# A change to a kernel

A Trainium2 kernel in raw Bass. Each change is traced through the code before it is run; then its result is given, and at the end why.

## The inputs

From the reference program:

~~~python
D_MODEL = 1024
BATCH = 1
SEQ = 1024
DEPTH = 1
D_MIX = D_MODEL
D_PLE = 256
DA = D_MIX // 2
HA = 4
DA_V = DA // HA
DA_QK = DA_V // 2
DB = D_MIX - DA
HB = 16
DB_H = DB // HB
D_IN = 3 * DA + 3 * DB
GRID_W = 64
WIN_R = 8
WIN_C = 16
Q_COLS = 16
K_COLS = 32
ROPE_THETA = 10000.0
EPS = 1e-6
Q_BLOCK = 128
NEG = -1e30
N_GROUPS = 4
EXPERTS_PER_GROUP = 8
N_EXPERTS = N_GROUPS * EXPERTS_PER_GROUP
TOP_K = 2
D_EXPERT = 512
MOE_BLOCK = 128
DEPTH_2 = 2
CHUNK = 64
D_MIX_2 = D_MODEL
D_RET = D_MIX_2 // 2
D_SB = D_MIX_2 - D_RET
RET_HEADS = 4
RET_HEAD_DIM = D_RET // RET_HEADS
SB_HEADS = 8
SB_HEAD_DIM = D_SB // SB_HEADS
ROPE_BASE = 10000.0
ADA_SCALE = 0.2
SPLIT_SIZES = [D_RET] * 4 + [D_SB] * 4
D_IN_2 = sum(SPLIT_SIZES)
_drawn_inputs = setup_inputs
def setup_inputs(seed=0):
    out = dict(first_inputs(seed))
    for name, value in second_inputs(seed + 1).items():
        if name != "x":
            out[name + "_2"] = value
    return out
def setup_inputs(seed=0):
    import zlib
    import numpy as np
    out = dict(_drawn_inputs(seed))
    spreads = {}
    factors = {'g_qa': 2.821,
     'g_ka': 2.707,
     'lam_q1': 2.734,
     'lam_k2': 6.045,
     'g_sub': 3.097,
     'g_qb': 8.0,
     'g_kb': 8.0,
     'rpb': 3.646,
     'g_ffn': 2.7,
     'g_plg': 8.0,
     'g_ple': 6.71,
     'norm_g_2': 8.0,
     'b_ada_2': 4.494,
     'final_g_2': 2.797}
    for name, (base, spread) in spreads.items():
        noise = np.random.default_rng([zlib.crc32(name.encode()), seed]).standard_normal(out[name].shape)
        drawn = base * np.exp(spread * noise) if base else spread * noise
        out[name] = __import__('jax').numpy.asarray(drawn.astype(out[name].dtype))
    for name, factor in factors.items():
        out[name] = (out[name] * factor).astype(out[name].dtype)
    return out
~~~

## The kernel

This version passes the check below. Parts that the changes do not touch are left out, as marked.

~~~python
import concourse.bass as bass
import numpy as np
from concourse import mybir
from contextlib import ExitStack
F = mybir.dt.float32
R = mybir.dt.float32r
BF = mybir.dt.bfloat16
I32 = mybir.dt.int32
ACT = mybir.ActivationFunctionType
ALU = mybir.AluOpType
X = mybir.AxisListType.X
P = 128
SEQ = 1024
DM = 1024
NT = SEQ // P
KT = DM // P
CH = 512
EPS = 1e-6
BIG = 1e30
class Scope:
    def __init__(self, nc, tag, stack):
        self.nc, self.tag, self.stack = nc, tag, stack
# ... lines 23 to 27 left out
    def sb(self, name, shape, dt=F):
        return self.stack.enter_context(self.nc.sbuf_tensor(f"{self.tag}_{name}", shape, dt))
    def sem(self, name):
        self.handles.append(self.nc.alloc_semaphore(name=f"{self.tag}_{name}"))
        return self.handles[-1]
    def pool_sem(self, name):
        return self.nc.alloc_semaphore(name=f"{self.tag}_{name}")
    def sems(self, name, n):
        return [self.sem(f"{name}{i}") for i in range(n)]
    def pool_sems(self, name, n):
        return [self.pool_sem(f"{name}{i}") for i in range(n)]
    def block(self):
        return self.stack.enter_context(self.nc.Block())
def row_to_all(row, n):
    return row.rearrange("(a n) -> a n", a=1).to_broadcast([P, n])
# ... lines 43 to 50 stand in the diff
    head = head and [head[o] for o in order]
    head_gain = {c: head_gain[o] for c, o in enumerate(order) if head_gain and o in head_gain}
    norm = gain is not None
# ... lines 54 to 64 left out
    with ExitStack() as stack:
        s = Scope(nc, tag, stack)
        x = k.x
        xh = s.sb("xh", [P, KT, SEQ], R)
        xl = s.sb("xl", [P, KT, SEQ], R)
# ... lines 70 to 76 stand in the diff
        raw_loaded, stored, extra_loaded = (s.sems(n, 2) for n in ("raw_loaded", "stored", "extra_loaded"))
        rows_loaded, consts_loaded = s.sem("rows_loaded"), s.sem("consts_loaded")
        early_loads = k.early_loads + (opening is not None)
        x_ss, x_ms, x_sd, x_rs, x_scaled, x_ready, x_turned, x_hi, x_lo = (s.sem(n) for n in (
            "x_ss", "x_ms", "x_sd", "x_rs", "x_scaled", "x_ready", "x_turned", "x_hi", "x_lo"))
        w_hi, w_lo, product, out_ready = (s.sem(n) for n in ("w_hi", "w_lo", "product", "out_ready"))
        t_hi, t_lo = s.sem("t_hi"), s.sem("t_lo")
        rows, consts = [], []
# ... lines 85 to 119 left out
                gate_b = s.sb("gate", [P, DM])
# ... lines 121 to 134 left out
        def _(sp):
# ... lines 136 to 141 left out
            for to, of in consts:
                sp.dma_start(to, of).then_inc(consts_loaded, 16)
            sp.dma_start(raw[1][:], w_v[:, :, columns(1)]).then_inc(raw_loaded[1], 16)
            def load_extra(c, t, p):
                rows = bass.ds(t * P, P)
                sp.dma_start(rt[p][:], resid[rows, columns(c)]).then_inc(extra_loaded[p], 16)
                if times is not None:
                    sp.dma_start(tt[p][:], times[rows, columns(c)]).then_inc(extra_loaded[p], 16)
            def tile(c, t, p, ahead):
                sp.wait_ge(out_ready, c * NT + t + 1)
                sp.dma_start(dst[bass.ds(t * P, P), columns(c)], out[p][:]).then_inc(stored[p], 16)
                if extras and ahead is not None:
                    load_extra(*ahead, p)
            def save(t):
                sp.wait_ge(f_ready, t + 1)
                sp.dma_start(final[1][t * P:(t + 1) * P, :], fx[t % FB][:]).then_inc(f_saved[t % FB], 16)
            if extras:
# ... lines 159 to 164 stand in the diff
                    sp.dma_start(raw[c % 2][:], w_v[:, :, columns(c + 2)]).then_inc(raw_loaded[c % 2], 16)
                elif c + 2 == C and after is not None:
                    sp.wait_ge(w_lo, KT * (C - 1) - DONE)
                    load_early(sp, k, *after)
# ... lines 169 to 183 left out
            for p in range(2):
                sp.wait_ge(stored[p], 16 * stored_chunks * NT // 2)
# ... lines 186 to 192 stand in the diff
                    pool.wait_ge(x_turned, 2 * j + p + 1)
                    pool.dma_start(x[p][:, 0:NK * P], src[bass.ds((2 * j + p + 2) * P, P), 0:NK * P]).then_inc(x_loaded[p], 16)
            if final is not None:
                pool.wait_ge(x_turned, NT)
                for t in range(NT):
                    pool.wait_ge(stored[t % 2], 16 * ((C - 1) * NT // 2 + t // 2 + 1))
                    if t >= FB:
                        pool.wait_ge(f_saved[t % FB], 16 * (t // FB))
                    pool.dma_start(fx[t % FB][:], dst[t * P:(t + 1) * P, :]).then_inc(f_loaded[t % FB], 16)
            if begin:
                pool.wait_ge(x_turned, NT)
                if norm:
                    pool.wait_ge(x_ready, NT)
                for to, row in zip(k.rows, begin):
                    pool.dma_start(to[:], row_to_all(row, DM)).then_inc(k.rows_begun, 16)
# ... lines 208 to 212 left out
        def _(act):
# ... lines 214 to 227 left out
            def take_turned(half):
                if turned is not None:
                    cols = slice(half * CH, (half + 1) * CH)
# ... lines 231 to 458 left out
        def _(pe):
            def turn(t):
# ... lines 461 to 468 stand in the diff
                    last = pe.transpose(psT[p][:, kt * P:(kt + 1) * P], x[p][:, kt * P:(kt + 1) * P], k.ident[:])
                last.then_inc(x_turned, 1)
# ... lines 471 to 514 left out
N_EXPERTS = N_GROUPS * PER_GROUP
# ... lines 516 to 520 left out
LAYERS = 2
D_PLE = 256
def router_phase(nc, k, src, gain, w_rg, w_re, consts, logit_fold, token_ids, p_src, w_ple, g_ple, ple, ahead_of_experts):
    NL = N_GROUPS + N_EXPERTS
    XB = NT
    KP = D_PLE // P
    rev, thresholds, block_no = consts[0:8], consts[8:8 + THRESHOLDS], consts[8 + THRESHOLDS:8 + THRESHOLDS + MAX_BLOCKS]
    with ExitStack() as stack:
# ... lines 529 to 533 left out
        HALF = P // 2
        w_group, w_expert, wr = s.sb("w_group", [P, KT, N_GROUPS]), s.sb("w_expert", [P, KT, N_EXPERTS]), s.sb("wr", [P, KT, HALF])
        halves, fold = [s.sb(f"halves{p}", [P, P]) for p in range(2)], s.sb("fold", [P, NL])
# ... lines 537 to 546 left out
        gmax, gsum, gate, kmax = (s.sb(n, [P, NT]) for n in ("gmax", "gsum", "gate", "kmax"))
# ... lines 548 to 557 left out
        blocks, upto, first = (s.sb(n, [P, N_EXPERTS]) for n in ("blocks", "upto", "first"))
# ... lines 559 to 575 left out
        x_loaded, x_stored = s.pool_sems("x_loaded", XB), s.pool_sems("x_stored", XB)
        gain_loaded, weights_loaded = s.sem("gain_loaded"), s.sem("weights_loaded")
        consts_loaded, cleared, spare_written = (s.sem(n) for n in ("consts_loaded", "cleared", "spare_written"))
        scattered, spare_h_written = s.pool_sem("scattered"), s.pool_sem("spare_h_written")
        x_ss, x_ms, x_sd, x_rs, x_ready, x_turned, x_out, logits = (s.sem(n) for n in (
            "x_ss", "x_ms", "x_sd", "x_rs", "x_ready", "x_turned", "x_out", "logits"))
# ... lines 582 to 852 left out
def expert_phase(nc, k, w1, w3, w2, h, after):
    HK = KT // 2
    YK = D_EXPERT // P
# ... lines 856 to 858 left out
    HM, YM = D_EXPERT // 4 * 3, DM // 4 * 3
    HQ, YQ = D_EXPERT // 4, DM // 4
    with ExitStack() as stack:
# ... lines 862 to 876 left out
        idx_loaded, row_loaded, gathered, stored = (s.pool_sem(n) for n in ("idx_loaded", "row_loaded", "gathered", "stored"))
        y_copied = s.sem("y_copied")
        h_used, y_used, x_turned, x_taken, silu_done, hid_ready, hid_turned, hid_taken, y_out = (s.sem(n) for n in (
            "h_used", "y_used", "x_turned", "x_taken", "silu_done", "hid_ready", "hid_turned", "hid_taken", "y_out"))
# ... lines 881 to 1019 left out
        def _(pe):
# ... lines 1021 to 1028 left out
            def up(n):
# ... lines 1030 to 1032 left out
                for j in range(4):
                    pe.wait_ge(h_loaded[j], 16 * (n + 1))
                    o = psH[j // 2]
                    for q in range(HK):
                        kt = (j % 2) * HK + q
                        first, end = kt == 0, kt == KT - 1
# ... lines 1039 to 1052 left out
            def down(n):
# ... lines 1054 to 1056 left out
                for j in range(2):
                    pe.wait_ge(y_loaded[j], 16 * (n + 1))
                    for i in range(HY):
                        q = j * HY + i
                        first, end = q == 0, q == YK - 1
                        for half in range(2):
                            cols = slice(0, CH) if half == 0 else slice(CH, YM)
# ... lines 1064 to 1077 left out
                down(n - 1)
                turn_hid(n)
# ... lines 1080 to 1086 stand in the diff
        qk_raw = [s.sb(f"raw{i}", [P, NT, DV]) for i in range(2)]
        v = [s.sb(f"v{b}", [P, NT, DV]) for b in range(2)]
        q_hi, q_lo, k_hi, k_lo = ([s.sb(f"{n}{b}", [P, SEQ], R) for b in range(2)] for n in ("q_hi", "q_lo", "k_hi", "k_lo"))
        TURN_AT = 2
# ... lines 1091 to 1107 left out
        consts_loaded, loaded = s.sem("consts_loaded"), s.sems("loaded", 3)
        turned, taken, lowered = s.sem("turned"), s.sem("taken"), s.sem("lowered")
# ... lines 1110 to 1112 left out
        did, dots_done, edots_done, ms_done, sd_done, final, stored = (s.sem(n) for n in (
# ... lines 1114 to 1116 left out
        rpb_sb = s.sb("rpb", [HB, OFFS * (2 * WIN_C - 1)])
        WB, GROUPS = 4, 4
        GP, SPAN = P // GROUPS, 3 * DM * LAYERS // HA
# ... lines 1120 to 1137 left out
        def _(sp):
# ... lines 1139 to 1142 left out
            def load(i, first):
                sp.dma_start((qk_raw[0], qk_raw[1], v[first[i] // DV % HA % 2])[i][:], proj[:, bass.ds(first[i], DV)].rearrange("(t p) d -> p t d", p=P)
                             ).then_inc(loaded[i], 16)
# ... lines 1146 to 1148 left out
            for to, row in list(zip(lam_b, lams)):
                sp.dma_start(to[:], row_to_all(row, DQK)).then_inc(consts_loaded, 16)
            sp.dma_start(gs[:], row_to_all(g_sub, DV)).then_inc(consts_loaded, 16)
# ... lines 1152 to 1154 left out
            for h in range(1, HA):
                first = [i * HA * DV + h * DV for i in range(3)]
                sp.wait_ge(turned, 4 * h)
# ... lines 1158 to 1163 left out
                    sp.wait_ge(pv_done, NT * (h - 1))
                load(2, first)
# ... lines 1166 to 1171 stand in the diff
            sp.wait_ge(stored, 16 * NT)
        @block.gpsimd
        def _(pool):
            lay_bias(pool, k, bias, rpb_sb, rpb, cleared, bias_laid)
            pool.memset(m_norm[:], 0.0).then_inc(norm_cleared, 1)
            pool.wait_ge(norm_cleared, 1)
            for g in range(GROUPS):
                part = slice(g * GP, (g + 1) * GP)
# ... lines 1180 to 1318 left out
        def _(dve):
# ... lines 1320 to 1354 left out
            def take_low(h, g):
                dve.wait_ge(taken, 4 * h + g + 1)
                cols = slice((g % 2) * CH, (g % 2 + 1) * CH)
# ... lines 1358 to 1395 left out
HB, DB_H, GRID, ROWS, WIN_R, WIN_C = 16, 32, 64, 16, 8, 16
OFFS = 2 * WIN_R - 1
PAIRS = HB // 2
QUADS = HB // 4
def lay_bias(pool, k, bias, rpb_sb, rpb, cleared, laid):
# ... lines 1401 to 1409 left out
    src = k.neg_rpb.rearrange("(p h) r w -> h p r w", h=2)
    def one(c, first, off):
        for h in range(2):
            pool.dma_start(k.bias_rows[bass.ds(c + h * GRID, 1), :, :, bass.ds(first, WIN_C)],
                           src[h:h + 1, :, :, bass.ds(off, WIN_C)]).then_inc(laid, 16)
    half = WIN_C // 2
    last = GRID - WIN_C
    with pool.Fori(0, half) as c:
        one(c, 0, WIN_C - 1 - c)
    with pool.Fori(half, last + half) as c:
        one(c, c - half, half - 1)
# ... lines 1421 to 1427 stand in the diff
        s = Scope(nc, "na", stack)
        STEPS, PIECES, TURN_AT = QUADS * ROWS, 8, 4
# ... lines 1430 to 1436 stand in the diff
        k_hi, k_lo = ([s.sb(f"{n}{i}", [P, SEQ], R) for i in range(2)] for n in ("k_hi", "k_lo"))
        sc = [[s.sb(f"sc{a}{b}", [P, CH]) for b in range(2)] for a in range(2)]
        e = [[s.sb(f"e{a}{b}", [P, CH]) for b in range(2)] for a in range(2)]
        eT = [s.sb(f"eT{b}", [P, CH]) for b in range(2)]
        spread = [s.sb(f"spread{a}", [P, QC]) for a in range(2)]
        inv_T = [s.sb(f"inv_T{a}", [P, GRID]) for a in range(2)]
# ... lines 1443 to 1456 stand in the diff
        multiplied, inverted, spread_done, factor_out, row_out = (s.sem(n) for n in (
            "multiplied", "inverted", "spread_done", "factor_out", "row_out"))
        block = s.block()
        def first_row(r):
# ... lines 1461 to 1468 stand in the diff
            def load_bias(q):
                sp.dma_start(bias[q % 2][:], k.bias_rows[:, 2 * q:2 * q + 2, :, :]).then_inc(bias_loaded[q % 2], 16)
            def load_v(q):
                own_v = slice(V0 + q * QC, V0 + (q + 1) * QC)
                sp.dma_start(v_even[q % 2][:], proj[:, own_v].rearrange("(t p) d -> p t d", p=P)).then_inc(v_loaded[q % 2], 16)
                sp.dma_start(v_odd[q % 2][:], proj[GRID:SEQ - GRID, own_v].rearrange("(t p) d -> p t d", p=P)
                             ).then_inc(v_loaded[q % 2], 16)
# ... lines 1476 to 1482 stand in the diff
                if q > 1:
                    sp.wait_ge(multiplied, ROWS * (q - 1))
# ... lines 1485 to 1490 stand in the diff
                pool.memset(part[:].bitcast(F), 0.0).then_inc(cleared, 1)
        @block.tensor
        def _(pe):
            def score(g):
# ... lines 1495 to 1498 left out
                if r == 0:
                    pe.wait_ge(lowered, PIECES * (q + 1))
                for i_pass, (qq, kk) in enumerate(((q_hi, k_hi), (q_lo, k_hi), (q_hi, k_lo))):
                    for b in range(2):
                        two = slice(b * 2 * DB_H, (b + 1) * 2 * DB_H)
                        last = pe.matmul(psS[b], qq[q % 2][two, r, 2 * b:2 * b + 2, :].rearrange("p h c -> p (h c)"),
                                         kk[q % 2][two, first_row(r) * GRID:first_row(r) * GRID + CH],
                                         start=(i_pass == 0), stop=(i_pass == 2))
# ... lines 1507 to 1520 stand in the diff
            score(1)
            for g in range(STEPS):
# ... lines 1523 to 1533 left out
                if r == 0:
                    pe.wait_ge(v_loaded[q % 2], 32 * (q // 2 + 1))
                pe.wait_ge(eT_ready, 2 * g + 2)
                for n in range(4):
                    row = first_row(r) + 2 * n
                    vv = (v_even if row % 2 == 0 else v_odd)[q % 2]
                    for h in range(4):
                        part = slice(h * DB_H, (h + 1) * DB_H)
# ... lines 1542 to 1548 left out
        def _(act):
            act.preload_act_table(ACT.Exp)
            def take_high(q, j):
# ... lines 1552 to 1558 left out
                for h in range(4):
                    part = slice(h * DB_H, (h + 1) * DB_H)
# ... lines 1561 to 1595 left out
        def _(dve):
# ... lines 1597 to 1625 left out
            def take_low(q, j):
                i, m = divmod(j, PIECES // 2)
                dve.wait_ge(taken, PIECES * q + j + 1)
                if i == 1:
                    cols = slice(m * PC, (m + 1) * PC)
                    dve.tensor_tensor(k_lo[q % 2][:, cols], psP[j % 2], k_hi[q % 2][:, cols].bitcast(F), ALU.subtract).then_inc(lowered, 1)
                    return
                for h in range(4):
                    part, rows = slice(h * DB_H, (h + 1) * DB_H), slice(m * PR, (m + 1) * PR)
                    last = dve.scalar_tensor_tensor(out=q_lo[q % 2][part, rows, h, :], in0=psP[j % 2][part, :].rearrange("p (r c) -> p r c", c=GRID),
                                                    scalar=-(DB_H ** -0.5), in1=q_hi[q % 2][part, rows, h, :].bitcast(F),
# ... lines 1637 to 1643 stand in the diff
            dve.wait_ge(bias_loaded[0], 16)
            dve.wait_ge(scored, 1)
# ... lines 1646 to 1650 left out
            for g in range(STEPS):
# ... lines 1652 to 1654 left out
                if g + 2 < STEPS:
                    dve.wait_ge(scored, g + 3)
                    if r == ROWS - 2:
                        dve.wait_ge(bias_loaded[(q + 1) % 2], 16 * ((q + 1) // 2 + 1))
# ... lines 1659 to 1663 left out
                    add_bias(g + 2)
                if q + 1 < QUADS and 0 <= r - TURN_AT - 1 < PIECES:
# ... lines 1666 to 1690 stand in the diff
            "stats_done", "moments_done", "ms_done", "rooted", "inverted", "shifted", "normed", "y_done"))
        PARTS = [(h, 0, NT) for h in range(HR - 1)] + [(HR - 1, 0, NT // 2), (HR - 1, NT // 2, NT)]
        block = s.block()
        def part(ap):
            return ap.rearrange("(t p) d -> p t d", p=P)
# ... lines 1696 to 1698 left out
        def _(sp):
            def load(h):
# ... lines 1701 to 1717 stand in the diff
            sp.wait_ge(stored, 16 * len(PARTS))
        @block.tensor
# ... lines 1720 to 1726 stand in the diff
                        for n in range(4):
                            last = pe.transpose(psT[b][:, n * P:(n + 1) * P], raw[h % 2][i][:, 4 * b + n, :], k.ident[:])
                        last.then_inc(turned, 1)
            def score(h):
# ... lines 1731 to 1738 left out
                if h == 0:
                    pe.wait_ge(v_loaded, 16)
# ... lines 1741 to 1768 left out
        def _(act):
            def take(h):
# ... lines 1771 to 1779 left out
                act.activation(kd[p][:], raw[p][1][:].rearrange("p t d -> p (t d)"), ACT.Copy, scale=k_dec[:, h:h + 1]).then_inc(kd_done, 1)
            def normalise(u, h, a, b):
# ... lines 1782 to 1787 left out
                for t in range(a, b):
                    last = act.activation(nrm[p][:, tile(t)], psX[p][:, tile(t)], ACT.Identity, scale=rs[p][:, t:t + 1],
# ... lines 1790 to 1796 stand in the diff
                if a == 0 and h + 2 < HR:
                    take(h + 2)
                normalise(u, h, a, b)
        @block.vector
        def _(dve):
            def decayed(h):
# ... lines 1803 to 1810 left out
                dve.tensor_tensor(tiles(qTd[p][:]), tiles(qT[p][:]), over_tiles(q_dec[:, h:h + 1, :], NT), ALU.mult).then_inc(qd_done, 1)
                for b in range(2):
                    cols = slice(b * CH, (b + 1) * CH)
# ... lines 1814 to 1842 left out
            def gated(u, h, a, b):
                p, ch = h % 2, slice(h * DR, (h + 1) * DR)
                dve.wait_ge(normed, u + 1)
# ... lines 1846 to 1852 stand in the diff
                moment(u, *part_)
                factors(u, *part_)
# ... lines 1855 to 1858 left out
                    gated(1, *PARTS[1])
                    decayed(3)
# ... lines 1861 to 1886 stand in the diff
            "hi0_done", "hi1_done", "lo_done", "summed", "carried", "weighed", "w_done", "product", "o_taken"))
        block = s_.block()
        def part(ap):
            return ap.rearrange("(t p) d -> p t d", p=P)
        def off(n):
            return max(P * UNITS[n][2] - CH * UNITS[n][1], 0)
        def cols(n):
            return slice(off(n), CH)
        def first(n):
# ... lines 1896 to 1902 left out
        def misc(n):
            pair, place = n // PER, n % PER
# ... lines 1905 to 1909 left out
        def wait_split_free(engine, n):
            if last(n):
                engine.wait_ge(summed, n + 1)
            else:
                engine.wait_ge(carried, carries_upto(n))
        @block.sync
        def _(sp):
            def load(pair):
# ... lines 1918 to 1930 stand in the diff
        @block.tensor
# ... lines 1932 to 1938 stand in the diff
            def score(n):
                pair, half, s = UNITS[n]
                p = pair % 2
                pe.wait_ge(lowered, 4 * (pair + 1))
# ... lines 1943 to 1967 left out
            def carry(n):
# ... lines 1969 to 1971 left out
                for i, part_ in enumerate((hi, lo)):
                    for a in range(2):
                        end = pe.matmul(psT[:, a, cols(n)], past_r[:], part_[n % 2][:, a, cols(n)], start=False, stop=(i == 1),
                                        skip_group_check=True)
                end.then_inc(carried, 1)
            def multiply(n):
# ... lines 1978 to 1984 stand in the diff
                    ch = (2 * pair + a) * DS
                    end = pe.matmul(psO[a * DS:(a + 1) * DS, cols(n)], v[:, s, ch:ch + DS], w[n % 2][:, a, cols(n)],
                                    start=first(n), stop=last(n), skip_group_check=True)
# ... lines 1988 to 2005 left out
        def _(act):
# ... lines 2007 to 2029 left out
            def high(n):
                if n < N:
# ... lines 2032 to 2034 left out
                    act.copy(hi[n % 2][:, 1, cols(n)], soft[n % 2][:, 1, cols(n)]).then_inc(hi1_done, 1)
            def weights(n):
                ap = w[n % 2][:, :, cols(n)]
                act.wait_ge(weighed, n + 1)
                act.activation(ap, ap, ACT.Exp).then_inc(w_done, 1)
            act.preload_act_table_set("natural_log_exp_and_others")
# ... lines 2041 to 2047 stand in the diff
            copy_z(0)
# ... lines 2049 to 2061 left out
        def _(dve):
            def lower(pair, group, bank):
# ... lines 2064 to 2067 left out
                to, of = ((k_lo, k_hi), (q_lo, q_hi))[group // 2]
# ... lines 2069 to 2095 left out
            def gate_o(i, n):
                pair, half = i // 2, 1 - i % 2
                dve.wait_ge(product, n + 1)
                own = k.gT[:, pair, half * CH:(half + 1) * CH]
# ... lines 2100 to 2120 left out
def build(nc, a, out):
    with ExitStack() as stack:
        k = Shared()
        k.ps = stack.enter_context(nc.psum_tensor("ps", [P, 8, CH], F))
        k.early, k.early_loads = stack.enter_context(nc.sbuf_tensor("early", [P, KT, CH], F)), 0
        k.early_loaded = stack.enter_context(nc.semaphore("early_loaded"))
        k.x = [stack.enter_context(nc.sbuf_tensor(f"x{p}", [P, DM], F)) for p in range(2)]
# ... lines 2128 to 2133 stand in the diff
        def scratch(name, shape, dt=F):
            return nc.dram_tensor(name, shape, dt).ap()
        k.tri_dram = a["triangle"]
# ... lines 2137 to 2140 left out
        proj, att, h3, h4, h5 = (scratch(n, [SEQ, w]) for n, w in (
            ("proj", 6 * CH), ("att", DM), ("h3", DM), ("h4", DM), ("h5", DM)))
        h1 = scratch("h1", [SEQ + P, DM])
        ple, proj2, y, mod = scratch("ple", [SEQ, DM]), scratch("proj2", [SEQ, 8 * CH]), scratch("y", [SEQ, DM]), scratch("mod", [LAYERS, 3, DM])
        x = a["x"][0]
        dense_phase(nc, k, "mix_in", x, a["w_in"][0], proj, ["normrope", "normrope", "copy", "norm", "norm", "copy"],
                    gain=a["g_mix"][0], rope=(a["cos_64"], a["sin_64"], DQK), head=[DQK, DQK, 0, DB_H, DB_H, 0],
# ... lines 2148 to 2158 stand in the diff
            for j in range(2):
                load_down(sp, k, a["w2"][0], slice(0, 1), j)
        experts = ExitStack()
        k.w_up = [experts.enter_context(nc.sbuf_tensor(f"w_up{j}", [P, KT // 2, CH], F)) for j in range(4)]
        k.w_down = [experts.enter_context(nc.sbuf_tensor(f"w_down{j}", [P, D_EXPERT // P // 2, DM], F)) for j in range(2)]
        k.up_loaded = [stack.enter_context(nc.semaphore(f"up_loaded{j}")) for j in range(4)]
        k.down_loaded = [stack.enter_context(nc.semaphore(f"down_loaded{j}")) for j in range(2)]
# ... lines 2166 to 2169 left out
        k.gT = stack.enter_context(nc.sbuf_tensor("gT", [P, HS * DS // P, SEQ], F))
        joint = ExitStack()
# ... lines 2172 to 2189 stand in the diff
def rope_table(dim):
    inv = (10000.0 ** (-np.arange(0, dim, 2, dtype=np.float32) / dim)).astype(np.float32)
    angle = (np.arange(SEQ, dtype=np.float32)[:, None] * inv[None, :]).astype(np.float32)
    return np.cos(angle), np.concatenate([-np.sin(angle), np.sin(angle)], axis=1)
def shape_constants():
# ... lines 2195 to 2202 left out
    c["neighbour"] = np.concatenate([(col % 64 // DB_H == p // GRID).astype(f), np.tile(np.eye(GRID, dtype=f), (2, 1))], axis=1)
# ... lines 2204 to 2210 left out
    decay = np.exp(np.abs(n[None, :] - n[:, None])[:, None, :] * log_gamma[None, :, None]) * allowed[:, None, :]
# ... lines 2212 to 2214 left out
    c["tile_decay"] = np.tile(np.exp(P * log_gamma), (P, 1)).astype(f)
# ... lines 2216 to 2231 left out
~~~

## The check

Each version is built for the chip and then run in the instruction-level simulator with its race detector on. The run must end, and the outputs must be finite and agree with the reference within bounds. A version can fail by a data race, a semaphore race, a deadlock, NaN or inf, wrong values, a read of memory that it has not written, or a refusal by the build. The simulator fills memory that was never written with NaN and refuses most reads of bytes that still belong to an earlier tile. The race detector takes semaphore waits and drains, with what follows from them, as order. Queue order serves between TensorE's matmuls and transposes, except in the row-tile case below; on another engine it does not order a compute instruction's write after an earlier compute instruction's read, whatever the distance. It also counts as data races, when nothing orders them, two engines on one PSUM bank and 32-partition quadrant, reads included; two matmuls from different row tiles of one tiling mode into one bank and quadrant; and two Pool instructions in which different Q7 cores both read or both write the same 16 partitions, the cores being counted from each operand's start partition. A wait on an engine's compute instruction covers its earlier compute instructions. Most reads of SBUF or PSUM bytes last written under another tensor's name are refused, padding included.

## Change 1, to the kernel above

~~~diff
--- before.py
+++ after.py
@@ -43,8 +43,28 @@
 def load_early(engine, k, w, first):
     engine.dma_start(k.early[:], w[:, first * CH:(first + 1) * CH].rearrange("(k p) n -> p k n", p=P)).then_inc(k.early_loaded, 16)
     k.early_loads += 1
+def load_rows_ahead(engine, k, src, cols):
+    for p in range(2):
+        engine.dma_start(k.x[p][:, 0:cols], src[p * P:(p + 1) * P, 0:cols]).then_inc(k.rows_ahead[p], 16)
+    k.ahead_loads += 1
+def load_retention_first(sp, k, proj, decay, q_decay, k_decay, tile_decay):
+    RET = HR * DR
+    for i in range(2):
+        sp.dma_start(k.ret_raw[i], proj[:, i * RET:i * RET + DR].rearrange("(t p) d -> p t d", p=P)).then_inc(k.ret_loaded[i], 16)
+    sp.dma_start(k.ret_dec, decay).then_inc(k.ret_consts_loaded, 16)
+    sp.dma_start(k.ret_k_dec, k_decay).then_inc(k.ret_consts_loaded, 16)
+    sp.dma_start(k.ret_t_dec, tile_decay).then_inc(k.ret_consts_loaded, 16)
+    sp.dma_start(k.ret_q_dec.rearrange("p h n -> p (h n)"), row_to_all(q_decay, HR * P)).then_inc(k.ret_consts_loaded, 16)
+def load_stick_first(sp, k, proj, consts):
+    S0, SB = 4 * HR * DR, HS * DS
+    for i in (1, 0):
+        sp.dma_start(k.stick_raw[i][:], proj[:, S0 + i * SB:S0 + i * SB + 2 * DS].rearrange("(t p) d -> p t d", p=P)).then_inc(k.stick_loaded[i], 16)
+    for i, of in enumerate(consts):
+        sp.dma_start(k.stick_con[:, i, :], of).then_inc(k.stick_con_loaded, 16)
+    sp.dma_start(k.stick_v[:], proj[:, S0 + 2 * SB:S0 + 3 * SB].rearrange("(t p) d -> p t d", p=P)).then_inc(k.stick_v_loaded, 16)
 def dense_phase(nc, k, tag, src, w, dst, kinds, gain=None, shift=None, rope=None, head=None,
-                head_gain=None, resid=None, gate=None, times=None, order=None, after=None, turned=None, begun=False, begin=None, final=None, opening=None):
+                head_gain=None, resid=None, gate=None, times=None, order=None, after=None, turned=None, begun=False, begin=None, final=None, opening=None,
+                rows_ahead=False, prepare=None):
     C = len(kinds)
     order = order or list(range(C))
     kinds = [kinds[o] for o in order]
@@ -70,7 +90,7 @@
         raw = [k.early, s.sb("raw", [P, KT, CH])]
         wh, wl = k.w_split if begun or begin else [s.sb(n, [P, 2, KT, CH], R) for n in ("wh", "wl")]
         SPLITS, DONE = C + 1 if begin else C, KT if begun else 0
-        begun_loads = k.begun_loads
+        begun_loads, ahead_loads = k.begun_loads, k.ahead_loads
         out = [s.sb(f"out{p}", [P, CH]) for p in range(2)]
         psT = [k.ps[:, b:b + 2, :].rearrange("p b n -> p (b n)") for b in (0, 4)]
         x_loaded = s.pool_sems("x_loaded", 2)
@@ -159,6 +179,12 @@
                 for p in range(2):
                     load_extra(0, p, p)
             for c in range(stored_chunks):
+                if prepare is not None and c == prepare[0]:
+                    sp.wait_ge(x_ready, NT)
+                    sp.wait_ge(x_turned, NT)
+                    for p in range(2):
+                        sp.wait_ge(stored[p], 16 * (c - 1) * NT // 2)
+                    prepare[1](sp)
                 if c + 2 < C:
                     if KT * (c + 1) > DONE:
                         sp.wait_ge(w_lo, KT * (c + 1) - DONE)
@@ -186,7 +212,7 @@
         @block.gpsimd
         def _(pool):
             for p in range(2):
-                if not begun:
+                if not begun and not rows_ahead:
                     pool.dma_start(x[p][:, 0:NK * P], src[p * P:(p + 1) * P, 0:NK * P]).then_inc(x_loaded[p], 16)
             with pool.Fori(0, NT // 2 - 1) as j:
                 for p in range(2):
@@ -461,8 +487,10 @@
                 p = t % 2
                 if norm:
                     pe.wait_ge(x_ready, t + 1)
+                elif rows_ahead and t < 2:
+                    pe.wait_ge(k.rows_ahead[p], 16 * ahead_loads)
                 else:
-                    pe.wait_ge(x_loaded[p], 16 * (t // 2 + 1))
+                    pe.wait_ge(x_loaded[p], 16 * (t // 2 + 1 - rows_ahead))
                 if t >= 2:
                     pe.wait_ge(x_lo, t - 1)
                 for kt in range(NK):
@@ -1080,7 +1108,7 @@
             down(N2 + 1)
 HA, DQK, DV = 4, 64, 128
 LAM_INIT = 0.8 - 0.6
-def diff_attention_phase(nc, k, proj, dst, lams, g_sub, rpb, c, w_ada, b_ada, norm_g, mod):
+def diff_attention_phase(nc, k, proj, dst, lams, g_sub, rpb, c, w_ada, b_ada, norm_g, mod, neighbour):
     TILES = HA * NT
     with ExitStack() as stack:
         s = Scope(nc, "da", stack)
@@ -1166,6 +1194,11 @@
             for i in range(KT * (HA - 1) + WB, KT * HA):
                 sp.wait_ge(ada_used, i - WB + 1)
                 load_ada(i)
+            sp.dma_start(k.na_own[:], neighbour[:, 0:4 * DB_H]).then_inc(k.na_consts_loaded, 16)
+            sp.dma_start(k.na_fold[:], neighbour[:, 4 * DB_H:4 * DB_H + GRID]).then_inc(k.na_consts_loaded, 16)
+            for i in range(2):
+                first = (3 + i) * CH
+                sp.dma_start(k.na_raw[i][:], proj[:, first:first + 4 * DB_H].rearrange("(t p) d -> p t d", p=P)).then_inc(k.na_loaded[i], 16)
             for t in range(NT):
                 sp.wait_ge(final, HA * (t + 1))
                 sp.dma_start(dst[t * P:(t + 1) * P, 0:HA * DV], o_all[:, t, :]).then_inc(stored, 16)
@@ -1421,7 +1454,7 @@
     with pool.Fori(last + half, GRID) as c:
         one(c, last, last - c + WIN_C - 1)
     pool.wait_ge(laid, 16 * (2 * GRID + 3))
-def neighbourhood_phase(nc, k, proj, consts, after):
+def neighbourhood_phase(nc, k, proj, att, after):
     Q0, K0, V0 = 3 * 512, 4 * 512, 5 * 512
     QC = 4 * DB_H
     with ExitStack() as stack:
@@ -1430,7 +1463,7 @@
         PC = SEQ * 2 // PIECES
         PR = PC // GRID
         bias = [s.sb(f"bias{i}", [P, 2, OFFS, GRID]) for i in range(2)]
-        raw = [s.sb(f"raw{i}", [P, NT, QC]) for i in range(2)]
+        raw, own, fold = k.na_raw, k.na_own, k.na_fold
         v_even = [s.sb(f"v_even{i}", [P, NT, QC]) for i in range(2)]
         v_odd = [s.sb(f"v_odd{i}", [P, NT - 1, QC]) for i in range(2)]
         q_hi, q_lo = ([s.sb(f"{n}{i}", [P, ROWS, 4, GRID], R) for i in range(2)] for n in ("q_hi", "q_lo"))
@@ -1443,14 +1476,12 @@
         neg_max = [[s.sb(f"neg_max{a}{b}", [P, 1]) for b in range(2)] for a in range(2)]
         total = [s.sb(f"total{a}", [P, 2]) for a in range(2)]
         inv = [s.sb(f"inv{a}", [P, 2]) for a in range(2)]
-        own = s.sb("own", [P, QC])
-        fold = s.sb("fold", [P, GRID])
         spare = s.sb("spare", [P, 3])
         psS = [k.ps[:, b, :] for b in range(2)]
         psT = [k.ps[:, 4 + b, :] for b in range(2)]
         psO, psR = ([k.ps[:, 6 + a, i * GRID:(i + 1) * GRID] for a in range(2)] for i in range(2))
         psP = [k.ps[:, 2 + a, 0:PC] for a in range(2)]
-        consts_loaded, loaded, v_loaded, bias_loaded = s.sem("consts_loaded"), s.sems("loaded", 2), s.sems("v_loaded", 2), s.sems("bias_loaded", 2)
+        loaded, v_loaded, bias_loaded = s.sems("loaded", 2), s.sems("v_loaded", 2), s.sems("bias_loaded", 2)
         spared, lowered, low_cleared = s.sem("spared"), s.sem("lowered"), s.sem("low_cleared")
         cleared, turned, taken = (s.sem(n) for n in ("cleared", "turned", "taken"))
         scored, biased, exped, e_turned, eT_ready = (s.sem(n) for n in ("scored", "biased", "exped", "e_turned", "eT_ready"))
@@ -1461,8 +1492,6 @@
             return min(max(r - WIN_R // 2, 0), ROWS - WIN_R)
         @block.sync
         def _(sp):
-            sp.dma_start(own[:], consts[:, 0:QC]).then_inc(consts_loaded, 16)
-            sp.dma_start(fold[:], consts[:, QC:QC + GRID]).then_inc(consts_loaded, 16)
             def load_qk(first):
                 for i in range(2):
                     sp.dma_start(raw[i][:], proj[:, bass.ds(first[i], QC)].rearrange("(t p) d -> p t d", p=P)).then_inc(loaded[i], 16)
@@ -1476,7 +1505,7 @@
             for q in range(QUADS):
                 if q > 0:
                     sp.wait_ge(turned, PIECES * q)
-                load_qk([Q0 + q * QC, K0 + q * QC])
+                    load_qk([Q0 + q * QC, K0 + q * QC])
                 if q > 1:
                     sp.wait_ge(biased, 2 * ROWS * (q - 1))
                 load_bias(q)
@@ -1485,6 +1514,7 @@
                 load_v(q)
                 if q == 1:
                     load_early(sp, k, *after)
+                    load_rows_ahead(sp, k, att, DM - QUADS * P)
         @block.gpsimd
         def _(pool):
             for part in (q_hi[0], q_hi[1], q_lo[1]):
@@ -1507,14 +1537,16 @@
                 last.then_inc(scored, 1)
             def turn(q, j):
                 i, m = divmod(j, PIECES // 2)
-                if m == 0:
-                    pe.wait_ge(loaded[i], 16 * (q + 1))
+                if m == 0 and isinstance(q, int) and q == 0:
+                    pe.wait_ge(k.na_loaded[i], 16)
+                elif m == 0:
+                    pe.wait_ge(loaded[i], 16 * q)
                 if PIECES * q + j > 1:
                     pe.wait_ge(lowered, PIECES * q + j - 1)
                 for n in range(2):
                     last = pe.transpose(psP[j % 2][:, n * P:(n + 1) * P], raw[i][:, 2 * m + n, :], k.ident[:])
                 last.then_inc(turned, 1)
-            pe.wait_ge(consts_loaded, 32)
+            pe.wait_ge(k.na_consts_loaded, 32)
             for j in range(PIECES):
                 turn(0, j)
             score(0)
@@ -1637,7 +1669,7 @@
                                                     op0=ALU.mult, op1=ALU.subtract)
                 last.then_inc(lowered, 1)
             dve.memset(q_lo[0][:].bitcast(F), 0.0).then_inc(low_cleared, 1)
-            dve.wait_ge(consts_loaded, 32)
+            dve.wait_ge(k.na_consts_loaded, 32)
             dve.wait_ge(low_cleared, 1)
             for j in range(PIECES):
                 take_low(0, j)
@@ -1666,25 +1698,23 @@
                     take_low(q + 1, r - TURN_AT - 1)
             out_of(STEPS - 1)
 HR, DR = 4, 128
-def retention_phase(nc, k, tag, proj, dst, decay, q_decay, k_decay, tile_decay):
+def retention_phase(nc, k, tag, layer, proj, dst, stick_consts):
     RET = HR * DR
     with ExitStack() as stack:
         s = Scope(nc, tag, stack)
-        raw = [[s.sb(f"raw{i}{p}", [P, NT, DR]) for i in range(2)] for p in range(2)]
+        raw = [k.ret_raw, [s.sb(f"raw{i}", [P, NT, DR]) for i in range(2)]]
         v, g = s.sb("v", [P, NT, RET]), s.sb("g", [P, NT, RET])
         qT, kT, kd, nrm = ([s.sb(f"{n}{p}", [P, SEQ]) for p in range(2)] for n in ("qT", "kT", "kd", "nrm"))
         qTd, sm, state = ([s.sb(f"{n}{p}", [P, SEQ]) for p in range(2)] for n in ("qTd", "sm", "state"))
         stats, moments = ([s.sb(f"{n}{p}", [P, NT, w]) for p in range(2)] for n, w in (("stats", 6), ("moments", 2)))
         ms, sd, rs, shift = ([s.sb(f"{n}{p}", [P, NT]) for p in range(2)] for n in ("ms", "sd", "rs", "shift"))
         y = s.sb("y", [P, NT, RET])
-        dec = s.sb("dec", [P, HR, P])
-        q_dec = s.sb("q_dec", [P, HR, P])
-        k_dec, t_dec = s.sb("k_dec", [P, HR]), s.sb("t_dec", [P, HR])
+        dec, q_dec, k_dec, t_dec = k.ret_dec, k.ret_q_dec, k.ret_k_dec, k.ret_t_dec
         psT = [k.ps[:, i, :] for i in range(2)]
         psKV = k.ps[:, 4:6, :].rearrange("p b n -> p (b n)")
         psX = [k.ps[:, b:b + 2, :].rearrange("p b n -> p (b n)") for b in (2, 6)]
         loaded = [s.sems(f"loaded{p}", 2) for p in range(2)]
-        v_loaded, g_loaded, consts_loaded, stored = (s.sem(n) for n in ("v_loaded", "g_loaded", "consts_loaded", "stored"))
+        v_loaded, g_loaded, stored = (s.sem(n) for n in ("v_loaded", "g_loaded", "stored"))
         turned, taken, kd_done, scored, kv_done, qd_done, sm_done, state_done, product = (s.sem(n) for n in (
             "turned", "taken", "kd_done", "scored", "kv_done", "qd_done", "sm_done", "state_done", "product"))
         stats_done, moments_done, ms_done, rooted, inverted, shifted, normed, y_done = (s.sem(n) for n in (
@@ -1701,17 +1731,13 @@
                 for i in range(2):
                     first = h * DR + i * RET
                     sp.dma_start(raw[h % 2][i][:], part(proj[:, first:first + DR])).then_inc(loaded[h % 2][i], 16)
-            load(0)
-            sp.dma_start(dec[:], decay).then_inc(consts_loaded, 16)
-            sp.dma_start(k_dec[:], k_decay).then_inc(consts_loaded, 16)
-            sp.dma_start(t_dec[:], tile_decay).then_inc(consts_loaded, 16)
-            sp.dma_start(q_dec[:].rearrange("p h n -> p (h n)"), row_to_all(q_decay, HR * P)).then_inc(consts_loaded, 16)
             sp.dma_start(v[:], part(proj[:, 2 * RET:3 * RET])).then_inc(v_loaded, 16)
             load(1)
             sp.dma_start(g[:], part(proj[:, 3 * RET:4 * RET])).then_inc(g_loaded, 16)
             for h in range(HR - 2):
                 sp.wait_ge(kd_done, h + 1)
                 load(h + 2)
+            load_stick_first(sp, k, proj, stick_consts)
             for u, (h, a, b) in enumerate(PARTS):
                 sp.wait_ge(y_done, u + 1)
                 sp.dma_start(part(dst[:, h * DR:(h + 1) * DR])[:, a:b, :], y[:, a:b, h * DR:(h + 1) * DR]).then_inc(stored, 16)
@@ -1720,7 +1746,10 @@
         def _(pe):
             def turn(h):
                 for i in range(2):
-                    pe.wait_ge(loaded[h % 2][i], 16 * (h // 2 + 1))
+                    if h == 0:
+                        pe.wait_ge(k.ret_loaded[i], 16 * (layer + 1))
+                    else:
+                        pe.wait_ge(loaded[h % 2][i], 16 * ((h + 1) // 2))
                     for b in range(2):
                         if 4 * h + 2 * i + b >= 2:
                             pe.wait_ge(taken, 4 * h + 2 * i + b - 1)
@@ -1790,7 +1819,7 @@
                                           bias=shift[p][:, t:t + 1])
                 last.then_inc(normed, 1)
             act.preload_act_table(ACT.Sqrt)
-            act.wait_ge(consts_loaded, 16 * 4)
+            act.wait_ge(k.ret_consts_loaded, 64 * (layer + 1))
             take(0)
             take(1)
             for u, (h, a, b) in enumerate(PARTS):
@@ -1846,7 +1875,7 @@
                 if h == 0:
                     dve.wait_ge(g_loaded, 16)
                 dve.tensor_tensor(y[:, a:b, ch], nrm[p][:, a * P:b * P].rearrange("p (t d) -> p t d", d=DR), g[:, a:b, ch], ALU.mult).then_inc(y_done, 1)
-            dve.wait_ge(consts_loaded, 16 * 4)
+            dve.wait_ge(k.ret_consts_loaded, 64 * (layer + 1))
             decayed(0)
             decayed(1)
             for u, part_ in enumerate(PARTS):
@@ -1861,26 +1890,24 @@
             gated(len(PARTS) - 1, *PARTS[-1])
 HS, DS = 8, 64
 Z_TOP = 40.0
-def stick_breaking_phase(nc, k, tag, proj, consts, after):
+def stick_breaking_phase(nc, k, tag, layer, proj, y, after):
     S0, SB = 4 * HR * DR, HS * DS
     UNITS = [(pair, half, s) for pair in range(HS // 2) for half in (1, 0) for s in range(4 * half + 3, -1, -1)]
     N = len(UNITS)
     PER = N // (HS // 2)
     with ExitStack() as stack:
         s_ = Scope(nc, tag, stack)
-        raw = [s_.sb(f"raw{i}", [P, NT, 2 * DS]) for i in range(2)]
-        v = s_.sb("v", [P, NT, SB])
+        raw, v, con = k.stick_raw, k.stick_v, k.stick_con
         q_hi, q_lo, k_hi, k_lo = ([s_.sb(f"{n}{p}", [P, SEQ], R) for p in range(2)] for n in ("q_hi", "q_lo", "k_hi", "k_lo"))
         z = [s_.sb(f"z{p}", [P, 2, CH]) for p in range(3)]
         soft, w = ([s_.sb(f"{n}{p}", [P, 2, CH]) for p in range(2)] for n in ("soft", "w"))
         hi, lo = ([s_.sb(f"{n}{p}", [P, 2, CH], R) for p in range(2)] for n in ("hi", "lo"))
-        con = s_.sb("con", [P, 3, P])
         mask_r, upto_r, past_r, ident_r = (s_.sb(n, [P, P], R) for n in ("mask_r", "upto_r", "past_r", "ident_r"))
         psZ = [k.ps[:, 2 * p:2 * p + 2, :] for p in range(2)]
         psT = k.ps[:, 4:6, :]
         psO = k.ps[:, 6, :]
         psM = k.ps[:, 7, :]
-        loaded, v_loaded, con_loaded = s_.sems("loaded", 2), s_.sem("v_loaded"), s_.sem("con_loaded")
+        loaded = s_.sems("loaded", 2)
         con_done, turned, taken, lowered, scored, copied, capped, exped, logged, softed = (s_.sem(n) for n in (
             "con_done", "turned", "taken", "lowered", "scored", "copied", "capped", "exped", "logged", "softed"))
         hi0_done, hi1_done, lo_done, summed, carried, weighed, w_done, product, o_taken = (s_.sem(n) for n in (
@@ -1918,13 +1945,10 @@
                 for i in (1, 0):
                     first_col = S0 + i * SB + pair * 2 * DS
                     sp.dma_start(raw[i][:], part(proj[:, first_col:first_col + 2 * DS])).then_inc(loaded[i], 16)
-            load(0)
-            for i, of in enumerate(consts):
-                sp.dma_start(con[:, i, :], of).then_inc(con_loaded, 16)
-            sp.dma_start(v[:], part(proj[:, S0 + 2 * SB:S0 + 3 * SB])).then_inc(v_loaded, 16)
             sp.wait_ge(turned, 4)
             load(1)
             load_early(sp, k, *after)
+            load_rows_ahead(sp, k, y, DM - SB)
             for pair in range(2, HS // 2):
                 sp.wait_ge(turned, 4 * pair)
                 load(pair)
@@ -1932,7 +1956,10 @@
         def _(pe):
             def turn(pair, group, bank):
                 i, b = (1 - group // 2), 1 - group % 2
-                pe.wait_ge(loaded[i], 16 * (pair + 1))
+                if pair == 0:
+                    pe.wait_ge(k.stick_loaded[i], 16 * (layer + 1))
+                else:
+                    pe.wait_ge(loaded[i], 16 * pair)
                 for t in range(4):
                     end = pe.transpose(bank[:, t * P:(t + 1) * P], raw[i][:, 4 * b + t, :], k.ident[:])
                 end.then_inc(turned, 1)
@@ -1978,7 +2005,7 @@
                 pair, half, s = UNITS[n]
                 pe.wait_ge(w_done, n + 1)
                 if n == 0:
-                    pe.wait_ge(v_loaded, 16)
+                    pe.wait_ge(k.stick_v_loaded, 16 * (layer + 1))
                 if first(n) and n > 0:
                     pe.wait_ge(o_taken, halves_before(n))
                 for a in range(2):
@@ -2041,7 +2068,7 @@
             for group in range(4):
                 take(0, group, psZ[group // 2][:, group % 2, :])
                 if group == 1:
-                    act.wait_ge(con_loaded, 48)
+                    act.wait_ge(k.stick_con_loaded, 48 * (layer + 1))
                     for i, to in enumerate((mask_r, upto_r, past_r)):
                         act.copy(to[:], con[:, i, :]).then_inc(con_done, 1)
                     act.copy(ident_r[:], k.ident[:]).then_inc(con_done, 1)
@@ -2128,6 +2155,16 @@
         k.rows = [stack.enter_context(nc.sbuf_tensor(f"rows{p}", [P, DM], F)) for p in range(2)]
         k.x_begun = [stack.enter_context(nc.semaphore(f"x_begun{p}")) for p in range(2)]
         k.rows_begun, k.begun_loads = stack.enter_context(nc.semaphore("rows_begun")), 0
+        k.rows_ahead, k.ahead_loads = [stack.enter_context(nc.semaphore(f"rows_ahead{p}")) for p in range(2)], 0
+        k.na_loaded, k.ret_loaded, k.stick_loaded = ([stack.enter_context(nc.semaphore(f"{n}{i}")) for i in range(2)] for n in (
+            "na_first_loaded", "ret_first_loaded", "stick_first_loaded"))
+        k.na_consts_loaded, k.ret_consts_loaded, k.stick_con_loaded, k.stick_v_loaded = (stack.enter_context(nc.semaphore(n)) for n in (
+            "na_consts_loaded", "ret_consts_loaded", "stick_con_loaded", "stick_v_loaded"))
+        k.na_raw = [k.x[i][:].rearrange("p (t d) -> p t d", t=NT) for i in range(2)]
+        k.na_own, k.na_fold = k.rows[0][:, 0:4 * DB_H], k.rows[0][:, 4 * DB_H:4 * DB_H + GRID]
+        k.ret_raw = [k.x[i][:].rearrange("p (t d) -> p t d", d=DR) for i in range(2)]
+        k.ret_dec, k.ret_q_dec = (k.rows[0][:, i * HR * P:(i + 1) * HR * P].rearrange("p (h n) -> p h n", n=P) for i in range(2))
+        k.ret_k_dec, k.ret_t_dec = (k.rows[1][:, i * HR:(i + 1) * HR] for i in range(2))
         k.ident = stack.enter_context(nc.sbuf_tensor("ident", [P, P], F))
         k.block_expert = stack.enter_context(nc.sbuf_tensor("block_expert", [P, MAX_BLOCKS + 2], I32))
         k.ident_loaded = stack.enter_context(nc.semaphore("ident_loaded"))
@@ -2148,11 +2185,11 @@
                     head_gain={0: a["g_qa"][0], 1: a["g_ka"][0], 3: a["g_qb"][0], 4: a["g_kb"][0]},
                     order=[2, 0, 1, 3, 4, 5], opening=(a["ident"], (a["w_in"][0], 2)))
         diff_attention_phase(nc, k, proj, att, [a[n][0] for n in ("lam_q1", "lam_k1", "lam_q2", "lam_k2")],
-                             a["g_sub"][0], a["rpb"][0], a["c_2"][0], a["w_ada_2"], a["b_ada_2"], a["norm_g_2"], mod)
+                             a["g_sub"][0], a["rpb"][0], a["c_2"][0], a["w_ada_2"], a["b_ada_2"], a["norm_g_2"], mod, a["neighbour"])
         with ExitStack() as mixer:
             k.att_T = mixer.enter_context(nc.sbuf_tensor("att_T", [P, QUADS, SEQ], F))
-            neighbourhood_phase(nc, k, proj, a["neighbour"], after=(a["w_out"][0], 0))
-            dense_phase(nc, k, "mix_out", att, a["w_out"][0], h1, ["resid"] * 2, resid=x, turned=k.att_T)
+            neighbourhood_phase(nc, k, proj, att, after=(a["w_out"][0], 0))
+            dense_phase(nc, k, "mix_out", att, a["w_out"][0], h1, ["resid"] * 2, resid=x, turned=k.att_T, rows_ahead=True)
         def first_expert(sp):
             for j in range(4):
                 load_up(sp, k, a["w1"][0], a["w3"][0], slice(0, 1), j)
@@ -2172,18 +2209,23 @@
         k.w_split = [joint.enter_context(nc.sbuf_tensor(n, [P, 2, KT, CH], R)) for n in ("wh", "wl")]
         dense_phase(nc, k, "ple_gate", h1, a["w_plg"][0], h3, ["gated"] * 2, gain=a["g_plg"][0], resid=h1, times=ple,
                     after=(a["w_in_2"][0], 2), begin=(mod[0, 1], mod[0, 0]))
+        def retention_first(sp):
+            load_retention_first(sp, k, proj2, a["decay"], a["q_decay"], a["k_decay"], a["tile_decay"])
         for l, (h_in, h_out) in enumerate(((h3, h4), (h4, h5))):
             dense_phase(nc, k, f"in{l}", h_in, a["w_in_2"][l], proj2,
                         ["rope", "rope", "copy", "silu", "copy", "copy", "copy", "silu_T"],
                         gain=mod[l, 1], shift=mod[l, 0], rope=(a["cos_128"], a["sin_128"], DR),
-                        order=[2, 0, 1, 4, 5, 6, 3, 7], begun=True)
+                        order=[2, 0, 1, 4, 5, 6, 3, 7], begun=True, prepare=(4, retention_first))
             joint.close()
-            retention_phase(nc, k, f"ret{l}", proj2, y, a["decay"], a["q_decay"], a["k_decay"], a["tile_decay"])
-            stick_breaking_phase(nc, k, f"stick{l}", proj2, (a["stick_mask"], a["stick_upto"], a["triangle"]),
-                                 after=(a["w_out_2"][l], 0))
+            with ExitStack() as pair:
+                k.stick_raw = [pair.enter_context(nc.sbuf_tensor(f"stick{l}_raw{i}", [P, NT, 2 * DS], F)) for i in range(2)]
+                k.stick_v = pair.enter_context(nc.sbuf_tensor(f"stick{l}_v", [P, NT, HS * DS], F))
+                k.stick_con = pair.enter_context(nc.sbuf_tensor(f"stick{l}_con", [P, 3, P], F))
+                retention_phase(nc, k, f"ret{l}", l, proj2, y, (a["stick_mask"], a["stick_upto"], a["triangle"]))
+                stick_breaking_phase(nc, k, f"stick{l}", l, proj2, y, after=(a["w_out_2"][l], 0))
             if l + 1 < LAYERS:
                 k.w_split = [joint.enter_context(nc.sbuf_tensor(f"{n}_{l}", [P, 2, KT, CH], R)) for n in ("wh", "wl")]
-            dense_phase(nc, k, f"out{l}", y, a["w_out_2"][l], h_out, ["resid"] * 2, resid=h_in, gate=mod[l, 2], turned=k.gT,
+            dense_phase(nc, k, f"out{l}", y, a["w_out_2"][l], h_out, ["resid"] * 2, resid=h_in, gate=mod[l, 2], turned=k.gT, rows_ahead=True,
                         after=(a["w_in_2"][l + 1], 2) if l + 1 < LAYERS else None,
                         begin=(mod[l + 1, 1], mod[l + 1, 0]) if l + 1 < LAYERS else None,
                         final=(a["final_g_2"], out[0]) if l + 1 == LAYERS else None)
~~~

### Trace

1. Hunks in order.
- Helpers: `load_rows_ahead` (writes `k.x[p]`, +16 on `k.rows_ahead[p]`), `load_retention_first` (`k.x`, `k.rows`), `load_stick_first` (`k.stick_*`).
- `dense_phase`: `rows_ahead` and `prepare`; a captured `ahead_loads`; a `prepare` call with waits in the SP loop; the first two Pool loads skipped; PE waits split.
- `diff_attention_phase`: SP loads `k.na_own`, `k.na_fold` (in `k.rows[0]`) and `k.na_raw` (in `k.x`).
- `neighbourhood_phase`: `raw, own, fold` become those views; first `load_qk` dropped; `load_rows_ahead` added at `q == 1`; waits moved.
- `retention_phase`: head 0 buffers in `k.x`, constants in `k.rows`; calls `load_stick_first`.
- `stick_breaking_phase`: raw, v, con come from `k`; `load_rows_ahead(sp, k, y, DM - SB)` added.
- `build`: new semaphores, views, a `pair` stack and call arguments.

2. Is the first neighbourhood load well placed? It runs in the SP block of `diff_attention_phase`, after mix_in. `k.na_raw[i]` is `k.x[i]` as [128, 8, 128], all 1024 columns. The source columns 1536 and 2048 of `proj` come from mix_in, whose SP waits `stored[p]` at the end. PE waits `k.na_loaded[i]` at 16 before `turn(0, ...)` for each i, and one DMA feeds each of those semaphores. `own` and `fold` take 128 + 64 columns of `k.rows[0]`, and PE and DVE both wait `k.na_consts_loaded` at 32, from exactly two DMAs. This closes.

3. Do the counts for later quads agree? `loaded[i]` receives one DMA for each of q = 1, 2, 3. The PE wait is `16 * q`: 16, 32, 48. Each load follows `sp.wait_ge(turned, PIECES * q)`: 8, 16, 24, so the previous quad is transposed out of `raw` first. This closes for the loads alone.

4. Where does `load_rows_ahead` sit among these loads? The SP loop by hand:
- q = 0: no `load_qk`; `load_bias(0)`; `load_v(0)`.
- q = 1: wait `turned >= 8`; `load_qk` writes `raw[0]` and `raw[1]`; `load_bias(1)`; the `multiplied` wait stands under `if q > 1` and is not taken; `load_v(1)`; `load_early`; then `load_rows_ahead(sp, k, att, DM - QUADS * P)`.
- q = 2: wait `turned >= 16`; `load_qk` writes `raw[0]`, `raw[1]`.
- q = 3: wait `turned >= 24`; the same.

The width is 1024 - 4*128 = 512, so the new DMA writes `k.x[p][:, 0:512]`. Is that the memory of `raw`? `raw, own, fold = k.na_raw, ...` and `k.na_raw = [k.x[i][:].rearrange(...)]`. Columns 0:512 of `k.x[i]` are `raw[i][:, 0:4, :]`, the first four row tiles of quad 1's q and k.

5. Does anything order those two writes? At q = 1 the only printed wait before both is `turned >= 8`, which covers quad 0's transposes. The `load_qk` DMA increments `loaded[p]`, on which SP never waits in the printed loop. Both DMAs come from one queue. By the Trainium skill's DMA page, two DMAs through the same engine are not ordered: data descriptors may finish their writes out of order, and only the full completion increment shows that data has landed. So two writes meet in `k.x[0][:, 0:512]`, and again in `k.x[1]`, with no order.

6. Do the readers add to it? `turn(1, j)` waits `loaded[i] >= 16` and transposes `raw[i][:, 2 * m + n, :]`; for m = 0 and 1 these are tiles 0 to 3, exactly columns 0:512. Nothing makes the rows-ahead DMA wait for `turned` to reach 16, nor makes the transposes wait on `k.rows_ahead`. The DMA write therefore also races with PE's reads. If it lands first among them, quad 1's scores are computed from `att`.

7. Could the later quads save the ahead rows? No: the q = 2 and q = 3 loads rewrite all 1024 columns of both `k.x` buffers, and SP waits on `turned` before each of them, never on `k.rows_ahead`. The q = 2 load's writes are also unordered with the ahead DMA. Then mix_out takes `elif rows_ahead and t < 2: pe.wait_ge(k.rows_ahead[p], 16 * ahead_loads)`, with `ahead_loads` 1, and transposes `x[p]` columns 0:512. With the usual landing order those hold quad 3's q and k, not rows 0:256 of `att`. Wrong values would follow even if every DMA landed in issue order.

8. Does the stick-breaking copy of the call share the fault? There `raw` is `k.stick_raw`, a tensor of its own. `k.x` held retention head 0 and, via `load(2)`, head 2, both consumed in the earlier retention block. `y` columns 0:512 were stored by retention, whose SP ends on `stored` at `16 * len(PARTS)`. `DM - SB` is 512. This place closes, and so does the Pool loop of `dense_phase`: t = 2 waits `x_loaded[0]` at 16*(1 + 1 - 1) = 16, matching its single earlier DMA.

9. Is `prepare` at c = 4 sound? It waits `x_ready` and `x_turned` at 8, so the rows and `x` are finished with. The `stored[p]` wait is 16*3*4 = 192, twelve stores per parity, chunks 0 to 2 of the order [2, 0, 1, ...]. That includes output chunks 0 and 1, the source of retention q and k. Whether a later store can lend increments to this wait depends on the `out[p]` reuse waits, which are left out. The retention consts count four DMAs per layer, 64*(layer + 1), which agrees.

10. Does space or semaphore use decide first? Retention gains two 4 KiB raws, 16 KiB of v and 1.5 KiB of con, and loses 8 KiB of raw and slightly over 4 KiB of tables: about +13.5 KiB net. The printed tensors of that phase with the persistent ones come to roughly 186 KiB, below the about 208 KiB usable, though the full total is not visible. Stick counts are one DMA per layer on each `k.stick_loaded[i]` and three on con (48), matching their waits. No cycle of waits appears in the changed lines.

11. Weighing: the fault in steps 4 to 7 is certain on every schedule, because no printed wait stands between `load_qk` at q = 1 and the ahead load into the same bytes of `k.x`. It comes during the neighbourhood phase, before mix_out could produce wrong values from the overwritten rows. The race detector is expected to report it first, as a write against a write or against PE's transposes of quad 1. The stale rows in mix_out rank second. The forecast is a data race.

Verdict before the run: it fails with a data race (chance of passing: 3 in 100).

### Result

The version failed with a data race.

~~~text
RaceCondition: Single-core race (core 0)
WRITE(x0) without proper synchronization with prior op WRITE(x0) that updates na_loaded0 to 16, but this WRITE only waited on na_loaded0 >= 0 since its last clear or decrement (112 increments before that are not counted). Both are SDMA packets (numbered per (queue, engine) ring, over the whole run, in the order their producers registered them): prior is packets on HWDGE queue of SP (qSPDynamicHW) engines 0,1,2,3,4,5,6,7,8,9,10,11,12,13,14,15 (#127 on engine 0); current is packets on HWDGE queue of SP (qSPDynamicHW) engines 0,1,2,3,4,5,6,7,8,9,10,11,12,13,14,15 (#133 on engine 0): same ring (en [cut]
Prior Instruction I-4774 :  SP DMACopy wait:S[na_turned]>=8 out=[dt.float32@x0_set:[[1024, 128], [128, 8], [1, 128]]] in=[dt.float32@proj_set+1664:[[3072, 128], [393216, 8], [1, 128]]] queue=qSPDynamicHW mode=Copy oob_is_err=True cce_op=AluOpType.bypass single_packet=False ant_dge_precooked=True  update:S[na_loaded0]+=16
Current Instruction I-4780 :  SP DMACopy out=[dt.float32@x0_set:[[1024, 128], [1, 512]]] in=[dt.float32@att_set:[[1024, 128], [1, 512]]] queue=qSPDynamicHW mode=Copy oob_is_err=True cce_op=AluOpType.bypass single_packet=False ant_dge_precooked=True  update:S[rows_ahead0]+=16
~~~

## Trying a fix

Steps 4 and 5 found this: I-4774 is the `q == 1` `load_qk` into x0 (`na_loaded0`, after `na_turned` >= 8), and I-4780 the unwaited `load_rows_ahead` with `rows_ahead0`. The ahead load must follow the last quad's transposes, `turned` at 32, which also cures steps 6 and 7.

~~~diff
--- before.py
+++ after.py
@@ -1515,5 +1515,6 @@
                 if q == 1:
                     load_early(sp, k, *after)
-                    load_rows_ahead(sp, k, att, DM - QUADS * P)
+            sp.wait_ge(turned, PIECES * QUADS)
+            load_rows_ahead(sp, k, att, DM - QUADS * P)
         @block.gpsimd
         def _(pool):
~~~

After the loop, `turned` at 32 covers PE's last read of both `raw` tensors, and PE waited for `loaded[i]` at 48 before it, so earlier writes and reads are ordered. Nothing rewrites `k.x` before mix_out. `rows_ahead` still counts 16 per buffer, and SP holds no later load that PE needs, so no deadlock arises. The remaining risk is a hidden fault at `prepare`, in the retention or stick-breaking handover, which the first run never reached. Chance of passing: 85 in 100.

The patched version passed the check.

The pass confirms that the order supplied is enough, and that `prepare` and the later handovers raise no fault in the check; the patched version was not run on a chip. The wait for `turned` at 32 cures the fault. It gives up the ahead load's early start: the load can now overlap only the steps that follow the last quad's transposes. The stick-breaking call needs no mending, since `raw` there is `k.stick_raw`.

## Why change 1 failed

The message reports the two unordered writes on one ring, and the Trainium skill's DMA page gives the rule: one queue does not order a write after an earlier write, and a wait for the full completion increment does. Before the change `raw` was the phase's own tensor and no ahead rows were loaded, so the two writes could not meet.

A chip would be harmed (not run): with every DMA landing in issue order, `mix_out` would still transpose quad 3's q and k.

The trace in hindsight. The forecast of a data race was right, and steps 4 and 5 decided it. Step 6 is loose in "If it lands first among them": the ahead write spoils quad 1 only if it lands after `load_qk`'s write and before the transposes. Landing before both, it is overwritten and quad 1 is right. Step 7's second fault, stale rows in `mix_out`, is absent from the patched version. Steps 9 and 10 left open the `out[p]` reuse waits and the full space total, on left-out lines. The patched version shows that neither fails the check.

To carry over. When a prefetch is put into a buffer that a phase uses as its own load target, check that its DMA is ordered after the last load and the last read of those bytes, and that no later loop trip rewrites them before the prefetched data is used.
